# A change to a kernel

A Trainium2 kernel in Tile. Each change is traced through the code before it is run; then its result is given, and at the end why.

## The inputs

From the reference program:

~~~python
D_MODEL = 1024
BATCH = 1
SEQ = 256
DEPTH = 2
CHUNK = 64
Q_BLOCK = 128
NORM_EPS = 1e-6
MLA_HEADS = 8
MLA_Q_LORA = 512
MLA_KV_LORA = 256
MLA_NOPE = 128
MLA_ROPE = 64
MLA_V = 128
MLA_WIDTH = MLA_HEADS * MLA_V
ROPE_BASE = 10000.0
RWKV_HEAD = 64
RWKV_HEADS = D_MODEL // RWKV_HEAD
RWKV_WIDTH = RWKV_HEADS * RWKV_HEAD
RWKV_DECAY_LORA = 64
RWKV_AAA_LORA = 64
RWKV_SHIFT_COLS = 3 * RWKV_WIDTH + RWKV_DECAY_LORA + RWKV_AAA_LORA
RWKV_GN_EPS = 64e-5
GLA_HEADS = 4
GLA_KEY_WIDTH = D_MODEL // 2
GLA_WIDTH = D_MODEL
GLA_DK = GLA_KEY_WIDTH // GLA_HEADS
GLA_DV = GLA_WIDTH // GLA_HEADS
GLA_GATE_LORA = 16
GLA_GATE_NORM = 16.0
IN_SIZES = (
    MLA_Q_LORA, MLA_KV_LORA, MLA_ROPE, MLA_WIDTH,
    RWKV_SHIFT_COLS, RWKV_WIDTH,
    GLA_KEY_WIDTH, GLA_KEY_WIDTH, GLA_WIDTH, GLA_GATE_LORA, GLA_WIDTH,
    D_MODEL, D_MODEL, D_MODEL,
)
N_IN = sum(IN_SIZES)
kernel_name = "hybrid_mla_rwkv7_gla_stream_block"
_first_inputs = setup_inputs
~~~

The reference program's inputs, by name, type and shape:

~~~text
x: float32 [1, 256, 1024]
c: float32 [1, 1024]
positions: int32 [1, 256]
ada_w: float32 [2, 1024, 3072]
ada_b: float32 [2, 3072]
norm_pre: float32 [2, 1024]
norm_post: float32 [2, 1024]
w_in: float32 [2, 1024, 12240]
rwkv_mu: float32 [2, 3200]
mla_q_norm: float32 [2, 512]
mla_kv_norm: float32 [2, 256]
mla_w_uq: float32 [2, 512, 1536]
mla_w_ukv: float32 [2, 256, 2048]
mla_w_o: float32 [2, 1024, 1024]
rwkv_w0: float32 [2, 1024]
rwkv_w2: float32 [2, 64, 1024]
rwkv_a0: float32 [2, 1024]
rwkv_a2: float32 [2, 64, 1024]
rwkv_k_k: float32 [2, 1024]
rwkv_k_a: float32 [2, 1024]
rwkv_r_k: float32 [2, 16, 64]
rwkv_ln_w: float32 [2, 1024]
rwkv_ln_b: float32 [2, 1024]
rwkv_w_o: float32 [2, 1024, 1024]
gla_w2: float32 [2, 16, 512]
gla_b: float32 [2, 512]
gla_norm: float32 [2, 256]
gla_w_o: float32 [2, 1024, 1024]
w_out: float32 [2, 1024, 1024]
~~~

## The kernel

This version passes the check below. Parts that the changes do not touch are left out, as marked.

~~~python
import math
from contextlib import ExitStack
import numpy as np
import concourse.bass as bass
import concourse.tile as tile
from concourse import mybir
from concourse._compat import with_exitstack
F32 = mybir.dt.float32
F32R = mybir.dt.float32r
I32 = mybir.dt.int32
AF = mybir.ActivationFunctionType
ALU = mybir.AluOpType
AX = mybir.AxisListType
PSUM = bass.MemoryType.PSUM
DRAM = bass.MemoryType.DRAM
P = 128
T = 256
D = 1024
KD = 8
DEPTH = 2
# ... lines 21 to 24 left out
GLA_SCALE = 128 ** -0.5
# ... lines 26 to 32 left out
S_GQ, S_GK, S_GV, S_GZ, S_GATE_C = 7, 9, 11, 15, 19
S_CQ, S_CKV, S_MZ, S_GATE_A, S_RZ, S_GATE_B = 29, 31, 32, 36, 40, 44
# ... lines 35 to 52 left out
        hi = Fraction(round(f * 4096), 4096)
# ... lines 54 to 56 left out
def trunk(
# ... lines 58 to 66 left out
    wo: bass.AP,
    wout: bass.AP,
    par: bass.AP,
# ... lines 70 to 76 stand in the diff
    nc = tc.nc
    V, A, G, PE = nc.vector, nc.scalar, nc.gpsimd, nc.tensor
    const = ctx.enter_context(tc.tile_pool(name="const", bufs=1))
    wts = ctx.enter_context(tc.tile_pool(name="wts", bufs=2))
    lay = ctx.enter_context(tc.tile_pool(name="lay", bufs=1))
    rw = ctx.enter_context(tc.tile_pool(name="rw", bufs=1))
# ... lines 83 to 89 stand in the diff
    xt = const.tile([P, 2, D], F32, name="xt")
    nc.sync.dma_start(xt, x.rearrange("(i p) d -> p i d", p=P))
    cb = const.tile([P, D], F32, name="cb")
# ... lines 93 to 100 stand in the diff
        off += n
        return cs[:, off - n:off]
    ident = cut(P)
    ones = cut(P)
    gmask = cut(64)
    amask = cut(P)
    m32 = cut(T)
    m64 = cut(T)
# ... lines 109 to 121 stand in the diff
    def rope_tables():
        with tc.tile_pool(name="rope", bufs=1, side="right") as rp:
            posi = rp.tile([P, T], I32, name="posi")
            nc.scalar.dma_start(posi, pos.partition_broadcast(P))
            ang = rp.tile([P, T], F32, name="ang")
            V.tensor_copy(ang, posi)
            G.tensor_scalar(ang, ang, ifreq, None, ALU.mult)
            turn = rp.tile([P, T], F32, name="turn")
            pieces, inv2pi = _turn_pieces()
            def wrap(t):
                r = rp.tile([P, T], F32, tag="wrap", name="wrap", bufs=2)
                G.tensor_scalar(r, t, MAGIC, -MAGIC, ALU.add, ALU.add)
                G.tensor_sub(t, t, r)
            first = True
            for k, hi, lo in pieces:
                m = MAGIC * 2.0 ** k
                n = rp.tile([P, T], F32, tag="n", name="n", bufs=2)
                G.tensor_scalar(n, ang, m, -m, ALU.add, ALU.add)
                G.tensor_sub(ang, ang, n)
                a = rp.tile([P, T], F32, tag="ta", name="ta", bufs=2)
                G.tensor_scalar(a, n, 2.0 ** -k, hi, ALU.mult, ALU.mult)
                wrap(a)
                b = rp.tile([P, T], F32, tag="tb", name="tb", bufs=2)
                G.tensor_scalar(b, n, 2.0 ** -k, lo, ALU.mult, ALU.mult)
                G.tensor_add(a, a, b)
                if first:
                    G.tensor_copy(turn, a)
                else:
                    G.tensor_add(turn, turn, a)
                first = False
            b = rp.tile([P, T], F32, tag="tb", name="tb2", bufs=2)
            G.tensor_scalar(b, ang, inv2pi, None, ALU.mult)
            G.tensor_add(turn, turn, b)
            wrap(turn)
            A.activation(sinT, turn, AF.Sin, scale=TWO_PI_DOWN)
            t2 = rp.tile([P, T], F32, name="t2")
# ... lines 158 to 166 stand in the diff
        L = Layer()
        L.par = const.tile([P, NPAR], F32, tag="par", name=f"par{l}", bufs=2)
        nc.scalar.dma_start(L.par, par[l])
        L.w2a2 = const.tile([P, D], F32, tag="w2a2", name=f"w2a2_{l}", bufs=1)
        L.gw2 = const.tile([P, 512], F32, tag="gw2", name=f"gw2_{l}", bufs=1)
        L.mod = const.tile([P, 24], F32, tag="mod", name=f"mod{l}", bufs=2)
        L.der = const.tile([P, 25 + 8 + 8 + 8], F32, tag="der", name=f"der{l}", bufs=2)
        L.s1 = const.tile([P, 8], F32, tag="s1", name=f"s1_{l}", bufs=2)
        L.gcol = const.tile([P, 8], F32, tag="gcol", name=f"gcol{l}", bufs=2)
        L.p = lambda n, i=0, w=1: L.par[:, POFF[n] + i:POFF[n] + i + w]
# ... lines 177 to 182 left out
        L.omm = lambda n, i: L.der[:, POFF[n] - mu0 + i:POFF[n] - mu0 + i + 1]
        L.hw0 = lambda j: L.der[:, 25 + j:26 + j]
        L.ha0 = lambda j: L.der[:, 33 + j:34 + j]
        L.omka = lambda j: L.der[:, 41 + j:42 + j]
    def ada_part(L, l, n0, n1):
        for s in range(n0 // 2, n1 // 2):
            w = wts.tile([P, 2, D], F32, tag="wr", name=f"adaw{l}_{s}")
# ... lines 190 to 196 stand in the diff
        V.tensor_add(L.mod[:, 0:16], L.mod[:, 0:16], L.p("ada_b", 0, 16))
        V.scalar_tensor_tensor(L.s1, L.mod[:, 8:16], 1.0, L.p("norm_pre", 0, 8), ALU.add, ALU.mult)
# ... lines 199 to 210 stand in the diff
        hi, lo = w
        ah, al = act
        seq = [(hi, ah, k) for k in range(kt)] + [(hi, al, k) for k in range(kt)] + [(lo, ah, k) for k in range(kt)]
        for i, (wt, at, k) in enumerate(seq):
            PE.matmul(
                ps, wt[:, k * width + col:k * width + col + P], at(k),
                start=i == 0, stop=i == len(seq) - 1,
            )
    def dense_tok(ps, w, kt, width, col, n, act, st):
        hi, lo = w
        ah, al = act
        seq = [(hi, ah, k) for k in range(kt)] + [(hi, al, k) for k in range(kt)] + [(lo, ah, k) for k in range(kt)]
        for i, (wt, at, k) in enumerate(seq):
            PE.matmul(
                ps, at(k)[:, st * P:(st + 1) * P], wt[:, k * width + col:k * width + col + n],
                start=i == 0, stop=i == len(seq) - 1,
            )
    def dense_pair(src, name, act):
        w = weights(src, name)
        ps = ps_d.tile([P, 2, T], F32, tag="d", name=f"ps_{name}")
        for i in range(2):
            dense(ps[:, i], w, KD, 256, i * P, act)
        return ps
    def split(hi, lo, src, scale=None):
        if scale is None:
            A.copy(hi, src)
            V.tensor_sub(lo, src, hi.bitcast(F32))
        else:
            A.activation(hi, src, AF.Copy, scale=scale)
            V.scalar_tensor_tensor(lo, src, scale, hi.bitcast(F32), ALU.mult, ALU.subtract)
    def prenorm(L, l):
        hhi = lay.tile([P, KD, T], F32R, tag="hhi", name=f"hhi{l}")
        hlo = lay.tile([P, KD, T], F32R, tag="hlo", name=f"hlo{l}")
        with tc.tile_pool(name=f"pre{l}", bufs=1, side="right", reuse_waits="tile") as pp:
# ... lines 245 to 269 left out
        A.activation(dst, ps, AF.Identity, scale=L.omm(name, i))
        V.scalar_tensor_tensor(dst[:, 1:T], ps[:, 0:T - 1], L.p(name, i), dst[:, 1:T], ALU.mult, ALU.add)
    def rw_prep(L, l, qp, h, sh):
        R = Layer()
        R.vs = rw.tile([P, 4, T], F32, tag="vs", name=f"vs{l}{qp}")
        R.AR = rw.tile([P, 4, 8, 2, 32], F32, tag="AR", name=f"AR{l}{qp}")
        R.BK = rw.tile([P, 4, 8, 2, 32], F32, tag="BK", name=f"BK{l}{qp}")
        R.GC = rw.tile([P, 4, 8], F32, tag="GC", name=f"GC{l}{qp}")
        R.bon = rw.tile([32, T], F32, tag="bon", name=f"bon{l}{qp}")
        n = f"{l}{qp}"
        with tc.tile_pool(name=f"rp{n}", bufs=1, reuse_waits="tile") as rp:
# ... lines 281 to 285 left out
            rs = rp.tile([P, 4, T], F32, name="rs")
            G.memset(E1[:, :, :, 0:1], 1.0)
            for s in range(2):
# ... lines 289 to 296 stand in the diff
                    A.activation(tw[:, i], pw[:, i], AF.Tanh, scale=0.5, bias=L.hw0(j))
                for i in range(2):
                    j = qp * 4 + 2 * s + i
# ... lines 300 to 306 stand in the diff
                    E1[:, g2, :, 1:33].rearrange("p g c t -> p (g c) t"),
                    cum.rearrange("p g (c t) -> p (g c) t", t=32), AF.Exp)
                A.activation(E2[:, g2], cum, AF.Exp, scale=-1.0)
                G.tensor_scalar(av[:, g2], ta, 0.5, 0.5, ALU.mult, ALU.add)
            G.tensor_copy(R.GC, E1[:, :, :, 32])
            ssk = ps_m.tile([32, T], F32, tag="m", name="ssk")
# ... lines 313 to 320 stand in the diff
                    shifted(L, ks[:, g], ps[:, i], "mu_k", j)
                    G.tensor_scalar(k2[:, g], ks[:, g], L.p("k_k", j), None, ALU.mult)
                    A.activation(sq[:, i], k2[:, g], AF.Square)
# ... lines 324 to 326 left out
            rn = rp.tile([32, T], F32, name="rn")
            A.activation(rn, ssk, AF.Sqrt)
            V.tensor_scalar_max(rn, rn, 1e-12)
            V.reciprocal(rn, rn)
            bonp = ps_m.tile([32, T], F32, tag="m", name="bonp")
# ... lines 332 to 338 stand in the diff
                    shifted(L, rs[:, g], ps[:, i], "mu_r", j)
                    V.scalar_tensor_tensor(br[:, i], rs[:, g], L.p("r_k", j), ks[:, g], ALU.mult, ALU.mult)
# ... lines 341 to 347 stand in the diff
                    return ap.rearrange("p g (c t) -> p (g c) t", t=32)
                e1 = E1[:, g2].rearrange("p g c t -> p (g c) t")
                ar = R.AR[:, g2].rearrange("p g c s t -> p (g c) s t")
# ... lines 351 to 355 left out
            A.copy(R.bon, bonp)
            for s in range(2):
                ps = dense_pair(win[l, S_RV[qp] + s], f"rv{n}{s}", h)
# ... lines 359 to 367 stand in the diff
                for cc in range(4):
                    ch = 4 * c4 + cc
# ... lines 370 to 378 left out
                for qi in range(2):
                    V.tensor_mul(
                        Gm[:, 4 * c4:4 * c4 + 4, qi], gr[qi],
                        gmask.unsqueeze(1).unsqueeze(1).broadcast_to([P, 4, 2, 64]))
            dump(f"Gm{n}", Gm.rearrange("p c q s t -> p (c q s t)"))
            bd = dram.tile([8, 2, 4, 32, 32], F32, tag="bd", name=f"bd{n}")
# ... lines 385 to 397 stand in the diff
                tv = tm[:, 0:nr * w].rearrange("p (u t) -> p u t", t=w)
                G.tensor_mul(
                    tv, Xb[:, 0:nr, m:m + 1].broadcast_to([P, nr, w]),
                    Bb[:, m:m + 1, m + 1:32].broadcast_to([P, nr, w]))
                G.tensor_add(Xb[:, 0:nr, m + 1:32], Xb[:, 0:nr, m + 1:32], tv)
            xd = dram.tile([2, 16, 4, 16, 32], F32, tag="xd", name=f"xd{n}")
            nc.scalar.dma_start(
                xd.rearrange("r k g u t -> (r k g) (u t)"), Xb.rearrange("p u t -> p (u t)"))
            Xs = rc.tile([P, 16, 32], F32, name="Xs")
            for pr in range(2):
# ... lines 408 to 414 stand in the diff
            ST = None
            bdm = bmask.unsqueeze(1).unsqueeze(3).broadcast_to([P, 2, 4, 64])
            def rows(g):
                return slice(32 * g, 32 * g + 32)
            def chan(qi):
                return slice(64 * qi, 64 * qi + 64)
            heads = [(g, qi) for qi in range(2) for g in range(4)]
# ... lines 422 to 428 stand in the diff
                        bks, R.BK[:, :, ch].rearrange("p g s t -> p g (s t)"),
                        R.GC[:, :, ch:ch + 1].broadcast_to([P, 4, 64]))
# ... lines 431 to 437 left out
                else:
                    A.copy(tk, pt)
                    vb = rc.tile([P, 2, 4, 64], F32, tag="vb", name="vb", bufs=2)
# ... lines 441 to 450 left out
                zs = rc.tile([P, 2, 64], F32, tag="zs", name="zs", bufs=2)
                V.tensor_copy(zs, z)
# ... lines 453 to 459 stand in the diff
                    for qi in range(2):
                        for i, (t, vals) in enumerate(((1, vb), (0, ub))):
# ... lines 462 to 488 left out
            mean = rc.tile([P, 16], F32, name="mean")
            var = rc.tile([P, 16], F32, name="var")
# ... lines 491 to 497 stand in the diff
            V.reciprocal(var, var)
            V.tensor_mul(Y, Y, var.unsqueeze(2).broadcast_to([P, 16, 64]))
            for c4 in range(2):
                ps = ps_m.tile([P, 4, 4, 32], F32, tag="m", name="yT")
                for cc in range(4):
                    ch = 4 * c4 + cc
# ... lines 504 to 506 left out
                for g in range(4):
                    j = qp * 4 + g
                    A.activation(
                        orw[:, j, c4 * P:(c4 + 1) * P].rearrange("p (c t) -> p c t", t=32),
                        ps[:, :, g], AF.Identity, scale=L.p("ln_w", j), bias=L.p("ln_b", j))
# ... lines 512 to 519 stand in the diff
    def silu2(pool, src, name, h, tag):
        ps = dense_pair(src, name, h)
        t = pool.tile([P, 2, T], F32, tag=tag, name="tz", bufs=2)
        A.activation(t, ps, AF.Tanh, scale=0.5)
        V.scalar_tensor_tensor(t, t, 1.0, ps, ALU.add, ALU.mult)
        return t
    def project(pool, l, b, gate_slot, h, oh, merged, tag):
        for s in range(4):
            pg = dense_pair(win[l, gate_slot + s], f"gt{l}{b}{s}", h)
            tg = pool.tile([P, 2, T], F32, tag=tag, name="tg", bufs=2)
            A.activation(tg, pg, AF.Tanh, scale=0.5)
            po = dense_pair(wo[l, b, s], f"wo{l}{b}{s}", oh)
            m = merged[:, 2 * s:2 * s + 2]
            if b == 0:
                V.scalar_tensor_tensor(m, tg, 1.0, po, ALU.add, ALU.mult)
# ... lines 535 to 687 stand in the diff
                    ps = ps_d.tile([P, 2, T], F32, tag="d", name="ps_uq")
                    for i in range(2):
# ... lines 690 to 694 left out
                    else:
                        qr.append(rotate(ps, "qr"))
            pk = ps_m.tile([P, 2, T], F32, tag="m", name="pkr")
# ... lines 698 to 722 stand in the diff
                    hd = 2 * s + i
                    g = slice(32 * (hd % 4), 32 * (hd % 4) + 32)
# ... lines 725 to 735 left out
                    pr = mp.tile([P, 384], F32, tag="pr", name="pr", bufs=2)
# ... lines 737 to 761 left out
    def finish_rwkv(L, l, h, orw, merged):
        with tc.tile_pool(name=f"fr{l}", bufs=1, side="right", reuse_waits="tile") as fp:
# ... lines 764 to 772 left out
    def finish(L, l, merged):
        with tc.tile_pool(name=f"fin{l}", bufs=1, side="right", reuse_waits="tile") as fp:
# ... lines 775 to 808 left out
    L = load_params(0)
    ada_part(L, 0, 0, 16)
    ada_in(L)
    for l in range(DEPTH):
# ... lines 813 to 816 left out
        merged = lay.tile([P, KD, T], F32, tag="merged", name=f"merged{l}")
        sh = lay.tile([P, T], F32, tag="sh", name=f"sh{l}")
        krgl = lay.tile([P, T], F32, tag="krgl", name=f"krgl{l}")
        orw = rw.tile([P, KD, T], F32, tag="orw", name=f"orw{l}")
        ps = dense_pair(win[l, S_LORA], f"lora{l}", h)
# ... lines 822 to 838 stand in the diff
            ada_in(Ln)
            ada_gate(Ln)
# ... lines 841 to 846 left out
    for qp in range(2):
# ... lines 848 to 856 left out
    cq, ckv, kr, mz = 0, 512, 768, 832
    rr, rk, rv, wl, al, rz = 1856, 2880, 3904, 4928, 4992, 5056
    gq, gk, gv, gl, gz = 6080, 6592, 7104, 8128, 8144
    ga, gb, gc = 9168, 10192, 11216
    pad = -np.ones(48, np.int64)
    cols = [nat(wl, wl + 64), nat(al, al + 64), nat(kr, kr + 64), nat(gl, gl + 16), pad]
# ... lines 863 to 868 left out
def _slots(w, width):
    l, k, n = w.shape
    return np.ascontiguousarray(
        w.reshape(l, k // 128, 128, n // width, width).transpose(0, 3, 2, 1, 4)
    ).reshape(l, n // width, 128, k // 128 * width)
def _constants():
    p = np.arange(128)
    f = np.float32
    ident = np.eye(128, dtype=f)
    ones = np.ones((128, 128), f)
    j, t = p % 32, np.arange(32)
    gmask = np.concatenate([j[:, None] < t, j[:, None] <= t], 1).astype(f)
    amask = ((p[:, None] // 64 == p // 64) & (p[:, None] <= p)).astype(f)
    tok = np.arange(256)
    m32 = np.broadcast_to((tok % 32 != 0).astype(f), (128, 256))
    m64 = np.broadcast_to((tok % 64 != 0).astype(f), (128, 256))
    sel_r = np.zeros((128, 4, 32), f)
    sel_h = np.zeros((128, 4, 32), f)
    for g in range(4):
        sel_r[p, g, g * 2 + p // 64] = 1
        sel_h[:, g, g] = 1
# ... lines 890 to 910 stand in the diff
    nl = DEPTH
    cols = _w_in_columns()
    win = i["w_in"][:, :, np.maximum(cols, 0)]
    win[:, :, cols < 0] = 0
# ... lines 915 to 921 stand in the diff
    vecs = {
        "norm_pre": i["norm_pre"], "norm_post": i["norm_post"], "ada_b": i["ada_b"],
        "mu_l": mu[:, 3072:], "mu_r": mu[:, r], "mu_k": mu[:, 1024 + r], "mu_v": mu[:, 2048 + r],
        "w0": i["rwkv_w0"][:, r], "a0": i["rwkv_a0"][:, r], "k_k": i["rwkv_k_k"][:, r],
        "k_a": i["rwkv_k_a"][:, r], "r_k": i["rwkv_r_k"].reshape(nl, -1)[:, r],
        "ln_w": i["rwkv_ln_w"][:, r], "ln_b": i["rwkv_ln_b"][:, r],
        "q_norm": i["mla_q_norm"], "kv_norm": i["mla_kv_norm"],
# ... lines 929 to 942 stand in the diff
    from concourse.bass_utils import run_bass_kernel_spmd as _run
    nc = _bacc.Bacc("TRN2", target_bir_lowering=False, num_devices=1)
    arrays, args = {}, []
    for name, a in _layout(inputs).items():
        a = np.ascontiguousarray(a)
        arrays[f"in_{name}_dram"] = a
        args.append(nc.dram_tensor(f"in_{name}_dram", a.shape, mybir.dt.from_np(a.dtype), kind="ExternalInput").ap())
    args.append(nc.dram_tensor("out_0_dram", (256, 1024), F32, kind="ExternalOutput").ap())
# ... lines 951 to 954 left out
~~~

## The check

Each version is built for the chip and then run in the instruction-level simulator with its race detector on. The run must end, and the outputs must be finite and agree with the reference within bounds. A version can fail by a data race, a semaphore race, a deadlock, NaN or inf, wrong values, a read of memory that it has not written, or a refusal by the build. The simulator fills memory that was never written with NaN and refuses most reads of bytes that still belong to an earlier tile. Tile gives a tile its slot at its first write; tiles of one tag take their slots in the order in which the code first writes them, while other ready work may be reordered; a deadlock over slots is found when the kernel is built.

## Change 1, to the kernel above

~~~diff
--- before.py
+++ after.py
@@ -70,7 +70,6 @@
     w2a2: bass.AP,
     gw2: bass.AP,
     cst: bass.AP,
-    selt: bass.AP,
     out: bass.AP,
     dbg=None,
 ):
@@ -83,7 +82,8 @@
     dram = ctx.enter_context(tc.tile_pool(name="dram", bufs=2, space=DRAM))
     ps_d = ctx.enter_context(tc.tile_pool(name="ps_d", bufs=2, space=PSUM))
     ps_c = ctx.enter_context(tc.tile_pool(name="ps_c", bufs=2, space=PSUM))
-    ps_m = ctx.enter_context(tc.tile_pool(name="ps_m", bufs=4, space=PSUM))
+    ps_t = ctx.enter_context(tc.tile_pool(name="ps_t", bufs=1, space=PSUM))
+    ps_m = ctx.enter_context(tc.tile_pool(name="ps_m", bufs=3, space=PSUM))
     def dump(name, ap):
         if dbg is not None and name in dbg:
             nc.gpsimd.dma_start(dbg[name], ap)
@@ -93,8 +93,6 @@
     nc.scalar.dma_start(cb, c.partition_broadcast(P))
     cs = const.tile([P, cst.shape[1]], F32, name="cs")
     nc.scalar.dma_start(cs, cst)
-    st_ = const.tile([32, 2, 4, P], F32, name="st_")
-    nc.scalar.dma_start(st_, selt)
     off = 0
     def cut(n):
         nonlocal off
@@ -109,13 +107,14 @@
     sel_r = cut(128).rearrange("p (g m) -> p g m", g=4)
     sel_h = cut(128).rearrange("p (g m) -> p g m", g=4)
     rsel = cut(256).rearrange("p (s m) -> p s m", s=2)
-    xid = cut(512)
     bmask = cut(4)
     ifreq = cut(1)
     eps6 = cut(1)
     gneps = cut(1)
-    selt_r = st_[:, 0]
-    selt_h = st_[:, 1]
+    def selt_r(g):
+        return ident[0:32, 2 * g:2 * g + 2].unsqueeze(2).broadcast_to([32, 2, 64])
+    def selt_h(h):
+        return ident[0:32, h:h + 1].broadcast_to([32, P])
     one_b = ones[:, 0:1]
     cosT = const.tile([P, T], F32, name="cosT")
     sinT = const.tile([P, T], F32, name="sinT")
@@ -158,9 +157,10 @@
             G.tensor_scalar(t2, turn, 0.25, None, ALU.add)
             wrap(t2)
             A.activation(cosT, t2, AF.Sin, scale=TWO_PI_DOWN)
-    ct = const.tile([P, D], F32, name="ct")
-    A.activation(ct, cb, AF.Tanh, scale=0.5)
-    V.scalar_tensor_tensor(cb, ct, 1.0, cb, ALU.add, ALU.mult)
+    with tc.tile_pool(name="cact", bufs=1, side="right") as cp:
+        ct = cp.tile([P, D], F32, name="ct")
+        A.activation(ct, cb, AF.Tanh, scale=0.5)
+        V.scalar_tensor_tensor(cb, ct, 1.0, cb, ALU.add, ALU.mult)
     class Layer:
         pass
     def load_params(l):
@@ -190,7 +190,7 @@
             nc.sync.dma_start(w, ada[l, s])
             for i in range(2):
                 V.scalar_tensor_tensor(
-                    ct, w[:, i], 0.5, cb, ALU.mult, ALU.mult,
+                    w[:, i], w[:, i], 0.5, cb, ALU.mult, ALU.mult,
                     accum_out=L.mod[:, 2 * s + i:2 * s + i + 1],
                 )
     def ada_in(L):
@@ -199,12 +199,12 @@
     def ada_gate(L):
         V.tensor_add(L.mod[:, 16:24], L.mod[:, 16:24], L.p("ada_b", 16, 8))
         V.tensor_mul(L.gcol, L.mod[:, 16:24], L.p("norm_post", 0, 8))
-    def weights(src, name):
-        wr = wts.tile([P, 2048], F32, tag="wr", name=f"wr_{name}")
+    def weights(src, name, n=2048):
+        wr = wts.tile([P, n], F32, tag="wr", name=f"wr_{name}")
         nc.sync.dma_start(wr, src)
-        hi = wts.tile([P, 2048], F32R, tag="hi", name=f"hi_{name}")
+        hi = wts.tile([P, n], F32R, tag="hi", name=f"hi_{name}")
         A.copy(hi, wr)
-        lo = wts.tile([P, 2048], F32R, tag="lo", name=f"lo_{name}")
+        lo = wts.tile([P, n], F32R, tag="lo", name=f"lo_{name}")
         V.tensor_sub(lo, wr, hi.bitcast(F32))
         return hi, lo
     def dense(ps, w, kt, width, col, act):
@@ -289,8 +289,8 @@
                 g2 = slice(2 * s, 2 * s + 2)
                 pw = ps_m.tile([P, 2, T], F32, tag="m", name="pw")
                 pa = ps_m.tile([P, 2, T], F32, tag="m", name="pa")
-                tw = rp.tile([P, 2, T], F32, tag="t2", name="tw", bufs=4)
-                ta = rp.tile([P, 2, T], F32, tag="t2", name="ta", bufs=4)
+                tw = rp.tile([P, 2, T], F32, tag="t2", name="tw", bufs=3)
+                ta = rp.tile([P, 2, T], F32, tag="t2", name="ta", bufs=3)
                 for i in range(2):
                     j = qp * 4 + 2 * s + i
                     PE.matmul(pw[:, i], L.w2a2[0:64, j * P:(j + 1) * P], sh[0:64, :], start=True, stop=True)
@@ -300,7 +300,7 @@
                     PE.matmul(pa[:, i], L.w2a2[64:128, j * P:(j + 1) * P], sh[64:128, :], start=True, stop=True)
                     A.activation(ta[:, i], pa[:, i], AF.Tanh, scale=0.5, bias=L.ha0(j))
                 G.tensor_scalar(tw, tw, -0.5 * DECAY, -0.5 * DECAY, ALU.mult, ALU.add)
-                cum = rp.tile([P, 2, T], F32, tag="t2", name="cum", bufs=4)
+                cum = rp.tile([P, 2, T], F32, tag="t2", name="cum", bufs=3)
                 for i in range(2):
                     V.tensor_tensor_scan(cum[:, i], m32, tw[:, i], 0.0, ALU.mult, ALU.add)
                 A.activation(
@@ -313,8 +313,8 @@
             for s in range(2):
                 g2 = slice(2 * s, 2 * s + 2)
                 ps = dense_pair(win[l, S_RK[qp] + s], f"rk{n}{s}", h)
-                kam = rp.tile([P, 2, T], F32, tag="t2", name="kam", bufs=4)
-                sq = rp.tile([P, 2, T], F32, tag="t2", name="sq", bufs=4)
+                kam = rp.tile([P, 2, T], F32, tag="t2", name="kam", bufs=3)
+                sq = rp.tile([P, 2, T], F32, tag="t2", name="sq", bufs=3)
                 for i in range(2):
                     g = 2 * s + i
                     j = qp * 4 + g
@@ -332,7 +332,7 @@
             for s in range(2):
                 g2 = slice(2 * s, 2 * s + 2)
                 ps = dense_pair(win[l, S_RR[qp] + s], f"rr{n}{s}", h)
-                br = rp.tile([P, 2, T], F32, tag="t2", name="br", bufs=4)
+                br = rp.tile([P, 2, T], F32, tag="t2", name="br", bufs=3)
                 for i in range(2):
                     g = 2 * s + i
                     j = qp * 4 + g
@@ -341,7 +341,7 @@
                     PE.matmul(bonp, sel_r[:, g], br[:, i], start=g == 0, stop=g == 3)
                 bc = ps_m.tile([P, 2, T], F32, tag="m", name="bc")
                 for i in range(2):
-                    PE.matmul(bc[:, i], selt_r[:, 2 * s + i], rn, start=True, stop=True)
+                    PE.matmul(bc[:, i], selt_r(2 * s + i), rn, start=True, stop=True)
                 V.tensor_mul(k2[:, g2], k2[:, g2], bc)
                 G.tensor_mul(av[:, g2], av[:, g2], k2[:, g2])
                 def v3(ap):
@@ -359,9 +359,9 @@
                 for i in range(2):
                     shifted(L, R.vs[:, 2 * s + i], ps[:, i], "mu_v", qp * 4 + 2 * s + i)
         return R
-    def rw_chain(L, l, qp, R, orw):
+    def rw_chain(L, l, qp, R, orw, rc):
         n = f"{l}{qp}"
-        with tc.tile_pool(name=f"rc{n}", bufs=1, reuse_waits="tile") as rc:
+        if True:
             Gm = rc.tile([P, 8, 2, 2, 64], F32, name="Gm")
             for c4 in range(2):
                 gr = [ps_m.tile([P, 4, 2, 64], F32, tag="m", name="gram") for _ in range(2)]
@@ -385,13 +385,15 @@
             nc.scalar.dma_start(
                 bd.rearrange("c q g j t -> (g j) (c q) t"),
                 Gm.rearrange("p c q s t -> p (c q) s t")[:, :, 0, 0:32])
-            Bb = rc.tile([P, 32, 32], F32, name="Bb")
+            Bb = rc.tile([P, 32, 32], F32, tag="s4", name="Bb", bufs=2)
             for pr in range(2):
                 nc.scalar.dma_start(
                     Bb[64 * pr:64 * pr + 64].rearrange("p j t -> p (j t)"),
                     bd.rearrange("c q g j t -> (c q g) (j t)"))
-            Xb = rc.tile([P, 16, 32], F32, name="Xb")
-            G.tensor_copy(Xb.rearrange("p u t -> p (u t)"), xid)
+            Xb = rc.tile([P, 16, 32], F32, tag="s4", name="Xb", bufs=2)
+            G.memset(Xb, 0.0)
+            for pr in range(2):
+                G.memset(Xb[64 * pr:64 * pr + 64].rearrange("p u t -> p (u t)")[:, pr::34], 1.0)
             for m in range(31):
                 nr, w = m // 2 + 1, 31 - m
                 tm = rc.tile([P, 136], F32, tag="tm", name="tm", bufs=2)
@@ -408,7 +410,7 @@
                 nc.scalar.dma_start(
                     Xs[bass.ds(pr, 64, step=2)], xd[pr].rearrange("k g u t -> (g u) k t"))
             dump(f"Xs{n}", Xs.rearrange("p k t -> p (k t)"))
-            Y = rc.tile([P, 16, 64], F32, name="Y")
+            Y = rc.tile([P, 16, 64], F32, tag="s4", name="Y", bufs=2)
             STs = [rc.tile([P, 4, 2, 64], F32, name=f"ST{i}") for i in range(2)]
             for t in STs:
                 G.memset(t, 0.0)
@@ -422,7 +424,7 @@
             for ch in range(8):
                 last = ch == 7
                 tk = rc.tile([P, 3, P], F32, tag="tok", name="tok", bufs=2)
-                pt = ps_m.tile([P, 3, P], F32, tag="m", name="ptok")
+                pt = ps_t.tile([P, 3, P], F32, tag="t", name="ptok")
                 if not last:
                     bks = rc.tile([P, 4, 64], F32, tag="bks", name="bks", bufs=2)
                     G.tensor_mul(
@@ -453,7 +455,7 @@
                 u = ps_c.tile([P, 2, 64], F32, tag="c", name="u")
                 for g, qi in heads:
                     PE.matmul(u[rows(g), qi], Xs[rows(g), 2 * ch + qi], zs[rows(g), qi], start=True, stop=True)
-                ub = rc.tile([P, 2, 4, 64], F32, tag="ub", name="ub", bufs=2)
+                ub = rc.tile([P, 2, 4, 64], F32, tag="ub", name="ub", bufs=1)
                 V.tensor_mul(ub, u.unsqueeze(2).broadcast_to([P, 2, 4, 64]), bdm)
                 if not last:
                     sp = ps_c.tile([P, 4, 64], F32, tag="c", name="sp")
@@ -491,7 +493,7 @@
             V.tensor_reduce(mean, Y, AX.X, ALU.add)
             V.tensor_scalar_mul(mean, mean, 1.0 / 64)
             V.tensor_sub(Y, Y, mean.unsqueeze(2).broadcast_to([P, 16, 64]))
-            ysq = rc.tile([P, 16, 64], F32, name="ysq")
+            ysq = rc.tile([P, 16, 64], F32, tag="s4", name="ysq", bufs=2)
             A.activation(ysq, Y, AF.Square)
             V.tensor_reduce(var, ysq, AX.X, ALU.add)
             A.activation(var, var, AF.Sqrt, scale=1.0 / 64, bias=gneps)
@@ -512,8 +514,8 @@
             for s in range(2):
                 bc = ps_m.tile([P, 2, T], F32, tag="m", name="bc2")
                 for i in range(2):
-                    PE.matmul(bc[:, i], selt_r[:, 2 * s + i], R.bon, start=True, stop=True)
-                bv = rc.tile([P, 2, T], F32, tag="bv", name="bv", bufs=1)
+                    PE.matmul(bc[:, i], selt_r(2 * s + i), R.bon, start=True, stop=True)
+                bv = rc.tile([P, 2, T], F32, tag="vb", name="bv", bufs=2)
                 V.tensor_mul(bv, R.vs[:, 2 * s:2 * s + 2], bc)
                 o = orw[:, qp * 4 + 2 * s:qp * 4 + 2 * s + 2]
                 G.tensor_add(o, o, bv)
@@ -535,153 +537,155 @@
             else:
                 V.scalar_tensor_tensor(tg, tg, 1.0, po, ALU.add, ALU.mult)
                 G.tensor_add(m, m, tg)
-    def gla(L, l, h, krgl, merged):
-        with tc.tile_pool(name=f"gla{l}", bufs=1, side="right", reuse_waits="tile") as gp:
-            def big(name):
-                return gp.tile([P, 4, T], F32, tag="g4", name=name, bufs=9)
-            def small(name):
-                return gp.tile([P, 2, T], F32, tag="g2", name=name, bufs=2)
-            ab = big("ab")
-            mn = big("mn")
-            for s in range(2):
-                pg = ps_m.tile([P, 2, T], F32, tag="m", name="pg")
-                for i in range(2):
-                    hd = 2 * s + i
-                    PE.matmul(pg[:, i], L.gw2[64:80, hd * P:(hd + 1) * P], krgl[64:80, :], start=True, stop=True)
-                    A.activation(ab[:, hd], pg[:, i], AF.Abs, bias=L.p("gla_b", hd))
-                    V.tensor_scalar(mn[:, hd], pg[:, i], L.p("gla_b", hd), 0.0, ALU.add, ALU.min)
-            A.activation(ab, ab, AF.Exp, scale=-1.0)
-            A.activation(ab, ab, AF.Ln, bias=one_b)
-            G.tensor_sub(mn, mn, ab)
-            cum = big("cum")
+    def gla_gates(L, l, krgl, gp):
+        def big(name):
+            return gp.tile([P, 4, T], F32, tag="g4", name=name, bufs=6)
+        ab = big("ab")
+        mn = big("mn")
+        for s in range(2):
+            pg = ps_m.tile([P, 2, T], F32, tag="m", name="pg")
+            for i in range(2):
+                hd = 2 * s + i
+                PE.matmul(pg[:, i], L.gw2[64:80, hd * P:(hd + 1) * P], krgl[64:80, :], start=True, stop=True)
+                A.activation(ab[:, hd], pg[:, i], AF.Abs, bias=L.p("gla_b", hd))
+                V.tensor_scalar(mn[:, hd], pg[:, i], L.p("gla_b", hd), 0.0, ALU.add, ALU.min)
+        A.activation(ab, ab, AF.Exp, scale=-1.0)
+        A.activation(ab, ab, AF.Ln, bias=one_b)
+        G.tensor_sub(mn, mn, ab)
+        cum = big("cum")
+        for hd in range(4):
+            V.tensor_tensor_scan(cum[:, hd], m64, mn[:, hd], 0.0, ALU.mult, ALU.add)
+        e1, e2, ke = big("e1"), big("e2"), big("ke")
+        c4 = cum.rearrange("p h (c t) -> p (h c) t", t=64)
+        A.activation(e1, cum, AF.Exp, scale=1.0 / 16)
+        A.activation(e2, cum, AF.Exp, scale=-1.0 / 16)
+        G.tensor_sub(
+            ke.rearrange("p h (c t) -> p (h c) t", t=64),
+            c4[:, :, 63:64].broadcast_to([P, 16, 64]), c4)
+        A.activation(ke, ke, AF.Exp, scale=1.0 / 16)
+        el = gp.tile([P, 16], F32, name="el")
+        G.tensor_copy(el, e1.rearrange("p h (c t) -> p (h c) t", t=64)[:, :, 63])
+        return e1, e2, ke, el
+    def gla(L, l, h, gates, merged, gp):
+        def big(name):
+            return gp.tile([P, 4, T], F32, tag="g4", name=name, bufs=6)
+        def small(name):
+            return gp.tile([P, 2, T], F32, tag="g2", name=name, bufs=2)
+        e1, e2, ke, el = gates
+        qd = big("qd")
+        for s in range(2):
+            g2 = slice(2 * s, 2 * s + 2)
+            ps = dense_pair(win[l, S_GQ + s], f"gq{l}{s}", h)
+            V.scalar_tensor_tensor(qd[:, g2], ps, GLA_SCALE, e1[:, g2], ALU.mult, ALU.mult)
+        for s in range(2):
+            g2 = slice(2 * s, 2 * s + 2)
+            ps = dense_pair(win[l, S_GK + s], f"gk{l}{s}", h)
+            V.tensor_mul(e2[:, g2], e2[:, g2], ps)
+            V.tensor_mul(ke[:, g2], ke[:, g2], ps)
+        ki, kte = e2, ke
+        at = gp.tile([P, 2, 4, P], F32, tag="g4", name="at", bufs=6)
+        kt = gp.tile([P, 2, 4, P], F32, tag="g4", name="kt", bufs=6)
+        for st in range(2):
+            ts = slice(st * P, (st + 1) * P)
+            pk = ps_m.tile([P, 4, P], F32, tag="m", name="pk")
+            pa = ps_m.tile([P, 4, P], F32, tag="m", name="pat")
             for hd in range(4):
-                V.tensor_tensor_scan(cum[:, hd], m64, mn[:, hd], 0.0, ALU.mult, ALU.add)
-            e1, e2, ke = big("e1"), big("e2"), big("ke")
-            c4 = cum.rearrange("p h (c t) -> p (h c) t", t=64)
-            A.activation(e1, cum, AF.Exp, scale=1.0 / 16)
-            A.activation(e2, cum, AF.Exp, scale=-1.0 / 16)
-            G.tensor_sub(
-                ke.rearrange("p h (c t) -> p (h c) t", t=64),
-                c4[:, :, 63:64].broadcast_to([P, 16, 64]), c4)
-            A.activation(ke, ke, AF.Exp, scale=1.0 / 16)
-            el = gp.tile([P, 16], F32, name="el")
-            G.tensor_copy(el, e1.rearrange("p h (c t) -> p (h c) t", t=64)[:, :, 63])
-            qd = big("qd")
-            for s in range(2):
-                g2 = slice(2 * s, 2 * s + 2)
-                ps = dense_pair(win[l, S_GQ + s], f"gq{l}{s}", h)
-                V.scalar_tensor_tensor(qd[:, g2], ps, GLA_SCALE, e1[:, g2], ALU.mult, ALU.mult)
-            for s in range(2):
-                g2 = slice(2 * s, 2 * s + 2)
-                ps = dense_pair(win[l, S_GK + s], f"gk{l}{s}", h)
-                V.tensor_mul(e2[:, g2], e2[:, g2], ps)
-                V.tensor_mul(ke[:, g2], ke[:, g2], ps)
-            ki, kte = e2, ke
-            at = gp.tile([P, 2, 4, P], F32, tag="g4", name="at", bufs=9)
-            kt = gp.tile([P, 2, 4, P], F32, tag="g4", name="kt", bufs=9)
+                PE.transpose(pk[:, hd], kte[:, hd, ts], ident)
+            A.copy(kt[:, st], pk)
+            for hd in range(4):
+                PE.matmul(pa[:, hd], ki[:, hd, ts], qd[:, hd, ts], start=True, stop=True)
+            V.tensor_mul(at[:, st], pa, amask.unsqueeze(1).broadcast_to([P, 4, P]))
+        og = [big(f"og{i}") for i in range(2)]
+        ss = ps_m.tile([32, T], F32, tag="m", name="gss")
+        for hd in range(4):
+            w = weights(win[l, S_GV + hd], f"gv{l}{hd}")
+            ps = ps_d.tile([P, 2, T], F32, tag="d", name="ps_gv")
             for st in range(2):
-                ts = slice(st * P, (st + 1) * P)
-                pk = ps_m.tile([P, 4, P], F32, tag="m", name="pk")
-                pa = ps_m.tile([P, 4, P], F32, tag="m", name="pat")
-                for hd in range(4):
-                    PE.transpose(pk[:, hd], kte[:, hd, ts], ident)
-                A.copy(kt[:, st], pk)
-                for hd in range(4):
-                    PE.matmul(pa[:, hd], ki[:, hd, ts], qd[:, hd, ts], start=True, stop=True)
-                V.tensor_mul(at[:, st], pa, amask.unsqueeze(1).broadcast_to([P, 4, P]))
-            og = [big(f"og{i}") for i in range(2)]
-            ss = ps_m.tile([32, T], F32, tag="m", name="gss")
-            for hd in range(4):
-                w = weights(win[l, S_GV + hd], f"gv{l}{hd}")
-                ps = ps_d.tile([P, 2, T], F32, tag="d", name="ps_gv")
+                dense_tok(ps[:, st], w, KD, 256, 0, 256, h, st)
+            v = gp.tile([P, 2, T], F32, tag="v", name="v", bufs=2)
+            A.copy(v, ps)
+            S = [None]
+            for ch in range(3):
+                kv = ps_m.tile([P, T], F32, tag="m", name="kv")
+                r = slice(64 * (ch % 2), 64 * (ch % 2) + 64)
+                PE.matmul(kv, kt[r, ch // 2, hd], v[r, ch // 2], start=True, stop=True)
+                Sn = gp.tile([P, T], F32, tag="S", name="S", bufs=4)
+                if ch == 0:
+                    V.tensor_copy(Sn, kv)
+                else:
+                    V.scalar_tensor_tensor(Sn, S[ch], el[:, 4 * hd + ch:4 * hd + ch + 1], kv, ALU.mult, ALU.add)
+                S.append(Sn)
+            po = ps_m.tile([P, 2, T], F32, tag="m", name="po")
+            for dt in range(2):
+                dc = slice(dt * P, (dt + 1) * P)
                 for st in range(2):
-                    dense_tok(ps[:, st], w, KD, 256, 0, 256, h, st)
-                v = gp.tile([P, 2, T], F32, tag="v", name="v", bufs=2)
-                A.copy(v, ps)
-                S = [None]
-                for ch in range(3):
-                    kv = ps_m.tile([P, T], F32, tag="m", name="kv")
-                    r = slice(64 * (ch % 2), 64 * (ch % 2) + 64)
-                    PE.matmul(kv, kt[r, ch // 2, hd], v[r, ch // 2], start=True, stop=True)
-                    Sn = gp.tile([P, T], F32, tag="S", name="S", bufs=4)
-                    if ch == 0:
-                        V.tensor_copy(Sn, kv)
-                    else:
-                        V.scalar_tensor_tensor(Sn, S[ch], el[:, 4 * hd + ch:4 * hd + ch + 1], kv, ALU.mult, ALU.add)
-                    S.append(Sn)
-                po = ps_m.tile([P, 2, T], F32, tag="m", name="po")
-                for dt in range(2):
-                    dc = slice(dt * P, (dt + 1) * P)
-                    for st in range(2):
-                        first = max(1, 2 * st)
-                        PE.matmul(po[:, dt, st * P:(st + 1) * P], v[:, st, dc], at[:, st, hd], start=True, stop=False)
-                        for ch in range(first, 2 * st + 2):
-                            PE.matmul(
-                                po[:, dt, 64 * ch:64 * ch + 64], S[ch][:, dc],
-                                qd[:, hd, 64 * ch:64 * ch + 64], start=False, stop=ch == 2 * st + 1)
-                sq = small("gsq")
-                A.activation(sq, po, AF.Square)
-                V.tensor_copy(og[hd // 2][:, 2 * (hd % 2):2 * (hd % 2) + 2], po)
-                for dt in range(2):
-                    PE.matmul(ss, sel_h[:, hd], sq[:, dt], start=hd == 0 and dt == 0, stop=hd == 3 and dt == 1)
-            rn = gp.tile([32, T], F32, name="grn")
-            A.activation(rn, ss, AF.Sqrt, scale=1.0 / 256, bias=eps6[0:32])
-            V.reciprocal(rn, rn)
-            hi = [gp.tile([P, 4, T], F32R, tag="g4", name=f"ghi{i}", bufs=9) for i in range(2)]
-            lo = [gp.tile([P, 4, T], F32R, tag="g4", name=f"glo{i}", bufs=9) for i in range(2)]
-            for hd in range(4):
-                o = og[hd // 2][:, 2 * (hd % 2):2 * (hd % 2) + 2]
-                bc = ps_m.tile([P, T], F32, tag="m", name="gbc")
-                PE.matmul(bc, selt_h[:, hd], rn, start=True, stop=True)
-                for dt in range(2):
-                    V.scalar_tensor_tensor(o[:, dt], o[:, dt], L.p("gla_norm", dt), bc, ALU.mult, ALU.mult)
-                zs = silu2(gp, win[l, S_GZ + hd], f"gz{l}{hd}", h, "g2")
-                G.tensor_mul(o, o, zs)
-                s2 = slice(2 * (hd % 2), 2 * (hd % 2) + 2)
-                split(hi[hd // 2][:, s2], lo[hd // 2][:, s2], o)
-            dump(f"og{l}", og[0].rearrange("p k t -> p (k t)"))
-            oh = ((lambda k: hi[k // 4][:, k % 4]), (lambda k: lo[k // 4][:, k % 4]))
-            project(gp, l, 0, S_GATE_C, h, oh, merged, "g2")
-    def rms_channels(pool, src, kt, inv, gain, hi, lo, sqs, name):
-        ss = ps_m.tile([P, T], F32, tag="m", name=f"ss{name}")
-        for k in range(kt):
-            PE.matmul(ss, ones, sqs[k], start=k == 0, stop=k == kt - 1)
-        ri = pool.tile([P, T], F32, tag="ri", name=f"ri{name}", bufs=1)
-        A.activation(ri, ss, AF.Sqrt, scale=inv, bias=eps6)
-        V.reciprocal(ri, ri)
-        for k in range(kt):
-            V.scalar_tensor_tensor(src[:, k], src[:, k], gain(k), ri, ALU.mult, ALU.mult)
-        split(hi, lo, src)
+                    first = max(1, 2 * st)
+                    PE.matmul(po[:, dt, st * P:(st + 1) * P], v[:, st, dc], at[:, st, hd], start=True, stop=False)
+                    for ch in range(first, 2 * st + 2):
+                        PE.matmul(
+                            po[:, dt, 64 * ch:64 * ch + 64], S[ch][:, dc],
+                            qd[:, hd, 64 * ch:64 * ch + 64], start=False, stop=ch == 2 * st + 1)
+            sq = small("gsq")
+            A.activation(sq, po, AF.Square)
+            V.tensor_copy(og[hd // 2][:, 2 * (hd % 2):2 * (hd % 2) + 2], po)
+            for dt in range(2):
+                PE.matmul(ss, sel_h[:, hd], sq[:, dt], start=hd == 0 and dt == 0, stop=hd == 3 and dt == 1)
+        rn = gp.tile([32, T], F32, name="grn")
+        A.activation(rn, ss, AF.Sqrt, scale=1.0 / 256, bias=eps6[0:32])
+        V.reciprocal(rn, rn)
+        hi = [gp.tile([P, 4, T], F32R, tag="g4", name=f"ghi{i}", bufs=6) for i in range(2)]
+        lo = [gp.tile([P, 4, T], F32R, tag="g4", name=f"glo{i}", bufs=6) for i in range(2)]
+        for hd in range(4):
+            o = og[hd // 2][:, 2 * (hd % 2):2 * (hd % 2) + 2]
+            bc = ps_m.tile([P, T], F32, tag="m", name="gbc")
+            PE.matmul(bc, selt_h(hd), rn, start=True, stop=True)
+            for dt in range(2):
+                V.scalar_tensor_tensor(o[:, dt], o[:, dt], L.p("gla_norm", dt), bc, ALU.mult, ALU.mult)
+            zs = silu2(gp, win[l, S_GZ + hd], f"gz{l}{hd}", h, "g2")
+            G.tensor_mul(o, o, zs)
+            s2 = slice(2 * (hd % 2), 2 * (hd % 2) + 2)
+            split(hi[hd // 2][:, s2], lo[hd // 2][:, s2], o)
+        dump(f"og{l}", og[0].rearrange("p k t -> p (k t)"))
+        oh = ((lambda k: hi[k // 4][:, k % 4]), (lambda k: lo[k // 4][:, k % 4]))
+        project(gp, l, 0, S_GATE_C, h, oh, merged, "g2")
     def mla(L, l, h, krgl, merged):
         with tc.tile_pool(name=f"mla{l}", bufs=1, side="right", reuse_waits="tile") as mp:
             def pair(name, dt=F32):
-                return mp.tile([P, 2, T], dt, tag="p2", name=name, bufs=16)
+                return mp.tile([P, 2, T], dt, tag="p2", name=name, bufs=14)
             def rotate(ps, name):
-                a = mp.tile([P, 2, T], F32, tag="rot", name="rota", bufs=2)
-                b = mp.tile([P, 2, T], F32, tag="rot", name="rotb", bufs=2)
+                a = pair("rota")
+                b = pair("rotb")
                 V.tensor_mul(a, ps, cosT.unsqueeze(1).broadcast_to([P, 2, T]))
                 V.tensor_mul(b, ps, sinT.unsqueeze(1).broadcast_to([P, 2, T]))
                 r = pair(name)
                 G.tensor_sub(r[:, 0], a[:, 0], b[:, 1])
                 G.tensor_add(r[:, 1], a[:, 1], b[:, 0])
                 return r
-            with tc.tile_pool(name=f"mlc{l}", bufs=1, side="right", reuse_waits="tile") as cp:
-                def compress(slot, kt, inv, gname, nm):
-                    cx = cp.tile([P, kt, T], F32, tag="cx", name=f"cx{nm}", bufs=1)
-                    sqs = []
-                    for s in range(kt // 2):
-                        ps = dense_pair(win[l, slot + s], f"{nm}{l}{s}", h)
-                        A.copy(cx[:, 2 * s:2 * s + 2], ps)
-                        sq = cp.tile([P, 2, T], F32, tag="csq", name="csq", bufs=2)
-                        A.activation(sq, ps, AF.Square)
-                        sqs += [sq[:, 0], sq[:, 1]]
-                    hi = mp.tile([P, kt, T], F32R, name=f"{nm}hi")
-                    lo = mp.tile([P, kt, T], F32R, name=f"{nm}lo")
-                    rms_channels(cp, cx, kt, inv, lambda k: L.p(gname, k), hi, lo, sqs, nm)
-                    return (lambda k: hi[:, k]), (lambda k: lo[:, k])
-                cq = compress(S_CQ, 4, 1.0 / 512, "q_norm", "cq")
-                ckv = compress(S_CKV, 2, 1.0 / 256, "kv_norm", "ckv")
-            qn, qr, kn = [], [], []
+            def compress(slot, npair, inv, gname, nm):
+                cx, sqs = [], []
+                ss = ps_m.tile([P, T], F32, tag="m", name=f"ss{nm}")
+                for s in range(npair):
+                    ps = dense_pair(win[l, slot + s], f"{nm}{l}{s}", h)
+                    cx.append(pair("cx"))
+                    A.copy(cx[s], ps)
+                    sq = pair("csq")
+                    A.activation(sq, ps, AF.Square)
+                    for i in range(2):
+                        PE.matmul(ss, ones, sq[:, i], start=s + i == 0, stop=s == npair - 1 and i == 1)
+                ri = mp.tile([P, T], F32, tag="ri", name=f"ri{nm}", bufs=1)
+                A.activation(ri, ss, AF.Sqrt, scale=inv, bias=eps6)
+                V.reciprocal(ri, ri)
+                his, los = [], []
+                for s in range(npair):
+                    for i in range(2):
+                        V.scalar_tensor_tensor(cx[s][:, i], cx[s][:, i], L.p(gname, 2 * s + i), ri, ALU.mult, ALU.mult)
+                    his.append(pair(f"{nm}hi", F32R))
+                    los.append(pair(f"{nm}lo", F32R))
+                    split(his[s], los[s], cx[s])
+                return (lambda k: his[k // 2][:, k % 2]), (lambda k: los[k // 2][:, k % 2])
+            cq = compress(S_CQ, 2, 1.0 / 512, "q_norm", "cq")
+            ckv = compress(S_CKV, 1, 1.0 / 256, "kv_norm", "ckv")
+            qn, qr, kn, vm = [], [], [], []
             for s in range(3):
                 w = weights(uq[l, s], f"uq{l}{s}")
                 for e in range(2):
@@ -698,25 +702,25 @@
             for i in range(2):
                 PE.matmul(pk[:, i], rsel[0:64, i], krgl[0:64, :], start=True, stop=True)
             kr = rotate(pk, "kr")
-            w = weights(ukv[l, 0], f"uk{l}")
-            for e in range(4):
-                ps = ps_d.tile([P, 2, T], F32, tag="d", name="ps_uk")
-                for i in range(2):
-                    dense(ps[:, i], w, 2, 1024, (2 * e + i) * P, ckv)
-                t = pair("kn")
-                A.copy(t, ps)
-                kn.append(t)
-            w = weights(ukv[l, 1], f"uv{l}")
-            vm = []
-            for n in range(2):
+            def keys_values(n):
+                w = weights(ukv[l, 2 * n], f"uk{l}{n}", 1024)
+                for e in range(2):
+                    ps = ps_d.tile([P, 2, T], F32, tag="d", name="ps_uk")
+                    for i in range(2):
+                        dense(ps[:, i], w, 2, 512, (2 * e + i) * P, ckv)
+                    kn.append(pair("kn"))
+                    A.copy(kn[-1], ps)
+                w = weights(ukv[l, 2 * n + 1], f"uv{l}{n}", 1024)
                 for st in range(2):
                     ps = ps_d.tile([P, 512], F32, tag="d", name="ps_uv")
-                    dense_tok(ps, w, 2, 1024, n * 512, 512, ckv, st)
-                    t = pair("vm")
-                    A.copy(t.rearrange("p a b -> p (a b)"), ps)
-                    vm.append(t.rearrange("p a b -> p (a b)"))
+                    dense_tok(ps, w, 2, 512, 0, 512, ckv, st)
+                    t = pair("vm").rearrange("p a b -> p (a b)")
+                    A.copy(t, ps)
+                    vm.append(t)
             his, los = [], []
             for s in range(4):
+                if s % 2 == 0:
+                    keys_values(s // 2)
                 zs = silu2(mp, win[l, S_MZ + s], f"mz{l}{s}", h, "mz")
                 po = ps_c.tile([P, 2, T], F32, tag="c", name="pv")
                 for i in range(2):
@@ -822,17 +826,24 @@
         shifted(L, sh, ps[:, 0], "mu_l", 0)
         A.activation(sh[0:64], sh[0:64], AF.Tanh)
         A.copy(krgl[0:80], ps[0:80, 1])
-        if l == 0:
-            ada_part(L, 0, 16, 24)
-            ada_gate(L)
-            rope_tables()
+        glap = ExitStack()
+        gp = glap.enter_context(tc.tile_pool(name=f"gla{l}", bufs=1, side="right", reuse_waits="tile"))
+        gates = gla_gates(L, l, krgl, gp)
         R = rw_prep(L, l, 0, h, sh)
-        rw_chain(L, l, 0, R, orw)
-        gla(L, l, h, krgl, merged)
+        with tc.tile_pool(name=f"rc{l}0", bufs=1, reuse_waits="tile") as rc:
+            rw_chain(L, l, 0, R, orw, rc)
+            if l == 0:
+                ada_part(L, 0, 16, 24)
+                ada_gate(L)
+            gla(L, l, h, gates, merged, gp)
+            glap.close()
+            if l == 0:
+                rope_tables()
         R = rw_prep(L, l, 1, h, sh)
-        rw_chain(L, l, 1, R, orw)
-        dump(f"orw{l}", orw.rearrange("p k t -> p (k t)"))
-        mla(L, l, h, krgl, merged)
+        with tc.tile_pool(name=f"rc{l}1", bufs=1, reuse_waits="tile") as rc:
+            rw_chain(L, l, 1, R, orw, rc)
+            dump(f"orw{l}", orw.rearrange("p k t -> p (k t)"))
+            mla(L, l, h, krgl, merged)
         if l + 1 < DEPTH:
             Ln = load_params(l + 1)
             ada_part(Ln, l + 1, 0, 24)
@@ -890,21 +901,14 @@
     rsel = np.zeros((128, 2, 128), f)
     for s in range(2):
         rsel[s * 32 + p % 32, s, p] = 1
-    xid = np.zeros((128, 16, 32), f)
-    for u in range(16):
-        xid[p, u, 2 * u + p // 64] = 1
     freq = (10000.0 ** (-np.arange(0, 64, 2) / 64)).astype(f)
     cols = [
         ident, ones, gmask, amask, m32, m64, sel_r.reshape(128, -1), sel_h.reshape(128, -1),
-        rsel.reshape(128, -1), xid.reshape(128, -1), (p[:, None] // 32 == np.arange(4)).astype(f),
+        rsel.reshape(128, -1), (p[:, None] // 32 == np.arange(4)).astype(f),
         freq[p % 32][:, None],
         np.full((128, 1), EPS, f), np.full((128, 1), GN_EPS, f),
     ]
-    selt = np.zeros((32, 2, 4, 128), f)
-    for g in range(4):
-        selt[:, 0, g] = sel_r[:, g].T
-        selt[:, 1, g] = sel_h[:, g].T
-    return np.concatenate(cols, 1).astype(f), selt
+    return np.concatenate(cols, 1).astype(f)
 def _layout(inputs):
     i = {k: np.asarray(v) for k, v in inputs.items()}
     r = _perm_r()
@@ -915,7 +919,7 @@
     uq = i["mla_w_uq"].reshape(nl, 512, 8, 192)
     rope = uq[..., 128:].reshape(nl, 512, 2, 4, 2, 32).transpose(0, 1, 2, 4, 3, 5)
     uq = np.concatenate([uq[..., :128].reshape(nl, 512, 1024), rope.reshape(nl, 512, 512)], 2)
-    ukv = i["mla_w_ukv"].reshape(nl, 256, 8, 2, 128).transpose(0, 1, 3, 2, 4).reshape(nl, 256, 2048)
+    ukv = i["mla_w_ukv"].reshape(nl, 256, 2, 4, 2, 128).transpose(0, 1, 2, 4, 3, 5).reshape(nl, 256, 2048)
     wo = np.stack([i["gla_w_o"], i["mla_w_o"], i["rwkv_w_o"][:, r]], 1)
     ada = i["ada_w"].reshape(nl, 1024, 12, 2, 128).transpose(0, 2, 4, 3, 1)
     mu = i["rwkv_mu"]
@@ -929,14 +933,13 @@
         "gla_b": i["gla_b"], "gla_norm": i["gla_norm"],
     }
     par = np.concatenate([vecs[n].reshape(nl, s, 128).transpose(0, 2, 1) for n, s in _PARAM_SIZES], 2)
-    cst, selt = _constants()
     return {
         "x": i["x"].reshape(256, 1024), "c": i["c"].reshape(1024), "pos": i["positions"].reshape(256),
-        "ada": ada, "win": _slots(win, 256), "uq": _slots(uq, 512), "ukv": _slots(ukv, 1024),
+        "ada": ada, "win": _slots(win, 256), "uq": _slots(uq, 512), "ukv": _slots(ukv, 512),
         "wo": _slots(wo.reshape(nl * 3, 1024, 1024), 256).reshape(nl, 3, 4, 128, 2048),
         "wout": _slots(i["w_out"], 256), "par": par,
         "w2a2": np.concatenate([i["rwkv_w2"][:, :, r], i["rwkv_a2"][:, :, r]], 1),
-        "gw2": i["gla_w2"], "cst": cst, "selt": selt,
+        "gw2": i["gla_w2"], "cst": _constants(),
     }
 def kernel(**inputs):
     import concourse.bacc as _bacc
~~~

### Trace

1. Hunks in order.
   - `trunk` drops `selt`.
   - PSUM: `ps_m` goes from 4 to 3 bufs and `ps_t` (1 buf) is added for `ptok`.
   - `st_` and `xid` leave the constants. `selt_r(g)` and `selt_h(h)` become broadcast views of `ident`.
   - `ct` moves to a short right-side pool, and the ada product is written in place into `w[:, i]`.
   - `weights` gains `n`.
   - Tag `t2` goes from 4 to 3 bufs.
   - `rw_chain` takes `rc` from outside. `Bb`, `Xb`, `Y` and `ysq` share tag `s4` (2 bufs), `ub` gets 1 buf, and `bv` joins tag `vb`.
   - `gla` splits into `gla_gates` and `gla`, with tag `g4` from 9 to 6 bufs.
   - `mla` has tag `p2` from 16 to 14 bufs, with `rota`, `rotb` and the compress tiles in it. `ukv` is cut in four.
   - The main loop moves `ada_part`, `ada_gate` and `rope_tables`, and opens `gp` early.
   - Host layout: `xid` and `selt` go, and `ukv` is reordered.

2. PSUM banks: `ps_d` 2, `ps_c` 2, `ps_t` 1, `ps_m` 3, total 8. `ptok` is 384 floats, 1536 bytes, inside one bank. The Trainium skill's PSUM page gives 8 banks of 2 KiB, so it fits exactly.

3. Can three `m` slots starve a printed user? In `rw_prep`, `pw` and `pa` make two; `bonp` spans the `s` loop with one `bc`, also two. `gr` holds two. In `gla`, `gss` is open over all heads; `kv` is released after each `Sn` is written, then `po` takes one. Head 0 needs `kv`, `po`, then `gss`; head 3 holds `gss` and needs `kv`, then `po`. Three suffice, and the next `kv` only waits for an earlier reader that does not need it. In `compress`, `ss` stands alone while `dense_pair` uses `ps_d`. The attention's own `m` tiles are in omitted lines.

4. Broadcast selectors. The old `selt_r[m, g, p]` was 1 where `m == 2g + p//64`. The new view gives `ident[k, 2g + a]` at column `64a + b`, so 1 where `k == 2g + a`: equal, for g=0 and g=3 (columns 6 and 7). The old `selt_h` row `h` was all ones; `ident[k, h]` repeated 128 times matches. K is 32 partitions from 0 on both operands, both F32, and the free count is 2*64 = 128 for M. The stationary operand has a later dim of step 0, which stays inside the partition, as the Trainium skill's SBUF page requires of later dims. `ident` comes from `cs`, loaded before use.

5. Constant offsets. `cut(512)` for `xid` and its column block disappear together, between `rsel` and `bmask`. The order stays rsel, bmask, ifreq, eps6, gneps. `_layout` calls `_constants()`, which now returns one array. `selt` leaves both the dict and the signature, so the positional arguments still line up.

6. `Xb` identity. Old ones sat at flat `32u + 2u + p//64 = 34u + pr`. The new slice `pr::34` over 512 gives u=0 at `pr`, u=7 at `238+pr`, u=15 at `510+pr`, 16 entries for either pr. The 0.0 memset covers everything first, and Tile orders the overlap. Equal values.

7. Tag `s4`, two slots of 4096 bytes. `Bb` takes one and `Xb` the other. `Y` is first written inside the chunk chain; it needs `Bb` released, whose last reader is the m=30 multiply. That multiply does not depend on `Y`. `ysq` needs the slot of `Xb`, freed by the DMA to `xd`. `Y` and `ysq` are then the only two live. No circular wait.

8. `ub` with one slot: its matmuls in chunk ch read it, and chunk ch+1 rewrites it after them. Those matmuls need nothing from the later `ub`. `bv` is 512 floats, the size of `vb`, and comes after the last chunk. `t2`: `tw`, `ta`, `cum` are exactly three. In s=1 `tw` reuses the slot freed by the scan of s=0. `kam` and `sq` are two.

9. Tag `g4`, six slots. `ab`, `mn`, `cum`, `e1`, `e2`, `ke` fill them. `qd`, `at`, `kt` take those of `ab`, `mn`, `cum`. `og0` and `og1` take those of `e1` and of `e2` or `ke`, dead after the `pk`/`pa` loop. Then `hi0`, `lo0`, `hi1`, `lo1` need four: the remaining one plus `qd`, `at`, `kt`, dead after the last `po`. Four are free with `og0` and `og1` still held, total six. Closed with none to spare.

10. Tag `p2`, fourteen slots. After compression six are live (`cq` 4, `ckv` 2). Four `qn` make 10. The first rotation adds three, 13, and leaves 11; the second adds three, 14, and leaves 12. `cq` dies: 8. `kr` peaks at 11 and leaves 9. `keys_values(0)` adds four: 13. Does head pair 0 then overflow with its `hi`/`lo`? Its head indices make the first `qn` and `kn` dead by then, so 11 + 2 = 13. After pair 1 one more `qn`, `kn`, the first `qr` and two `vm` go: 8 + 2 = 10, and `keys_values(1)` gives 14. The exact reads lie in omitted lines, but the old count reached 15 of 16 at pair 0, so at most one extra tile is hidden there, and 13 + 1 still fits.

11. `ukv` layout: reshape to (2 halves, 4 heads, k/v, 128), transposed to (half, k/v, head, 128). The 512-wide slots are K0, V0, K1, V1, matching `2 * n` and `2 * n + 1`. Each slot is [128, 2*512] = 1024, as `weights(..., 1024)`. Column (2e+i)*128 reaches 384, within 512. `kn` and `vm` keep their append order.

12. Moves. `gla_gates` reads `krgl[64:80]`, just written by `A.copy(krgl[0:80]...)`. `cosT`/`sinT` are written after `gla`, before `mla` at l=0. `L.mod[:, 16:24]` is filled and `gcol` made before `finish`. `cb` stays in `const`. `merged` is first written by `gla` with b == 0, still ahead of `mla`. `gp` closes while `rc` is open, but on the other side, and `rope` opens on the right after that.

13. Space, bytes per partition. `const` 28172 (`cs` 5916, NPAR 133 from `vecs`), `wts` 49152, `lay` 26624, `rw` 29824: 133772. The printed `rc` tiles are Gm 8192, s4 8192, tm 1088, Xs 2048, STs 4096, tok 3072, bks 2048, vb 4096, ub 2048, zs 1024, mean and var 128: 36032, giving 169804. `gp`: 24576 + 4096 + 4096 + 4096 + 64 + 1024 = 37952, total 207756. The Trainium skill's SBUF page leaves about 208 KiB. Margin about 5,100, minus padding and any omitted `rc` tile. In `mla`: 28672 + 1024 + 4096 + 3072 printed gives 206668, with some omitted tiles. Tight, but no printed line exceeds it.

14. Forecast: values, slots and order close. The riskiest new access is the reuse of `g4` by `hi`/`lo`, closed by the last reads of `qd` and `at` in the `po` matmuls and of `kt` in the `kv` matmuls. The residual risk is a space refusal, then a slot deadlock in the omitted attention lines.

Verdict before the run: it passes the check (chance of passing: 77 in 100).

### Result

The version was refused by the build.

~~~text
AssertionError: matmul: the stationary operand (lhsT) lowers to [[1479, 32], [1, 2], [0, 64]], which must be a [K, M] pattern with exactly one free dimension (got 3 dims including the partition dim); slice or rearrange lhsT so its free dims merge (the compiler back end: "RHS AP can only have one free dimension")
  line 955, in kernel: trunk(tc, *args)
  line 832, in trunk: R = rw_prep(L, l, 0, h, sh)
  line 344, in rw_prep: PE.matmul(bc[:, i], selt_r(2 * s + i), rn, start=True, stop=True)
~~~

## Trying a fix

The message says that a stationary operand may have one free dimension, and that this one lowers to [[1479, 32], [1, 2], [0, 64]]. The 1479 is the row of `cs` in floats (5916 bytes) and 32 is K. The change's `selt_r(g)` sets the rest: two neighbouring `ident` columns, each repeated 64 times. Steps 1 and 0 cannot merge, so the right values do not help. The `bc2` matmuls on `R.bon` have the same slip; `selt_h` has one free dimension, [0, 128]. A repair has to spread column 2g + a over output partitions 64a to 64a + 63 with one free dimension in the stationary operand. One matmul per half does so. A materialised selector would cost 2048 bytes of a tight space.

~~~diff
--- before.py
+++ after.py
@@ -112,6 +112,9 @@
     eps6 = cut(1)
     gneps = cut(1)
-    def selt_r(g):
-        return ident[0:32, 2 * g:2 * g + 2].unsqueeze(2).broadcast_to([32, 2, 64])
+    def spread_r(ps, g, src):
+        for a in range(2):
+            PE.matmul(
+                ps[64 * a:64 * a + 64], ident[0:32, 2 * g + a:2 * g + a + 1].broadcast_to([32, 64]),
+                src, start=True, stop=True)
     def selt_h(h):
         return ident[0:32, h:h + 1].broadcast_to([32, P])
@@ -342,5 +345,5 @@
                 bc = ps_m.tile([P, 2, T], F32, tag="m", name="bc")
                 for i in range(2):
-                    PE.matmul(bc[:, i], selt_r(2 * s + i), rn, start=True, stop=True)
+                    spread_r(bc[:, i], 2 * s + i, rn)
                 V.tensor_mul(k2[:, g2], k2[:, g2], bc)
                 G.tensor_mul(av[:, g2], av[:, g2], k2[:, g2])
@@ -515,5 +518,5 @@
                 bc = ps_m.tile([P, 2, T], F32, tag="m", name="bc2")
                 for i in range(2):
-                    PE.matmul(bc[:, i], selt_r(2 * s + i), R.bon, start=True, stop=True)
+                    spread_r(bc[:, i], 2 * s + i, R.bon)
                 bv = rc.tile([P, 2, T], F32, tag="vb", name="bv", bufs=2)
                 V.tensor_mul(bv, R.vs[:, 2 * s:2 * s + 2], bc)
~~~

Each stationary operand becomes [[1479, 32], [0, 64]], one free dimension. The halves write partitions 0 to 63 and 64 to 127 of `bc`, which are whole quadrants, and nothing accumulates, so repeated `start=True` is harmless. No bytes or slots are added. The new risk is a 32 by 64 matmul; the step of 0 is shared with `selt_h`. The refusal came early in the build, so a space refusal or a slot deadlock may still be hidden. Chance of passing: 71 in 100.

The patched version passed the check.

The run confirms that single-column stationary operands with a step of 0 are accepted, in both halves and in `selt_h`, and that the values agree (the patched version was not run on a chip). The patch cures the fault and adds no waits beyond what the data needs. It gives up one matmul per selection for two. The `R.bon` site was mended too, but no run tested either site alone. No space refusal or deadlock was hidden behind the fault.

## Why change 1 failed

A plain matmul's stationary operand (no `perf_mode`) must lower to a [K, M] pattern with exactly one free dimension, by the build's own message. Two free dims that each have more than one element merge only when the outer step equals the inner step times the inner count; here the inner product is 0 and the outer step is 1. Before the change `selt_r[:, 2 * s + i]` was a slice of the stored `st_`, 128 contiguous elements, and so a single run.

On a chip. The build refuses this version, so no program exists and nothing reaches a chip.

The trace in hindsight. Step 4 went wrong. It proved the values equal, then closed legality with "The stationary operand has a later dim of step 0, which stays inside the partition". That SBUF rule concerns which partitions an operand reaches; how many free dims lhsT may have is a separate limit, which the step did not check. The step counted M as 2*64 = 128 but never wrote the pattern out. It also treated `selt_r` and `selt_h` as alike, though only the second keeps one free dim.

Step 14 then named the reuse of `g4` as the riskiest new access and left space and slots as the residual risk, so the operand's shape was not among the risks. The patched version leaves the tags and their slot counts as the change set them, and it passed.

Step 10 is loose: its lifetimes in `mla` are partly inferred from the old count, since the reads lie in left-out lines. The pass shows that the fourteen slots suffice, not that each count in that step is right.

To carry over. When a change gives a plain matmul (no `perf_mode`) a new view as its stationary operand, a broadcast view above all, write out its [step, count] list and check that the free dims merge into one. A step-1 dim followed by a step-0 repeat does not merge, while a single column repeated has one free dim. Equal values do not settle whether the pattern is legal.
